# A change to a kernel

A Trainium2 kernel in Tile. Each change is traced through the code before it is run; then its result is given, and at the end why.

## The inputs

From the reference program:

~~~python
D_MODEL = 1024
BATCH = 1
SEQ = 128
DEPTH = 2
DEC_BATCH = 1
DEC_SEQ = 1024
PAST_LEN = 128
GRID_W = 64
EPS = 1e-6
ROPE_BASE = 10000.0
BLOCK = 128
NEG_INF = -1e30
D_RNN = 1024
RNN_BLOCKS = 8
RNN_BW = D_RNN // RNN_BLOCKS
CONV_W = 4
CONV_LEFT = (CONV_W - 1) // 2
LRU_C = 8.0
MLA_HEADS = 8
MLA_NOPE = 64
MLA_ROPE = 32
MLA_V = 64
Q_LORA = 384
KV_LORA = 256
MLA_WIDTH = MLA_HEADS * MLA_V
SWA_HEADS = 8
SWA_KV_HEADS = 2
SWA_GROUPS = SWA_HEADS // SWA_KV_HEADS
SWA_HD = 64
WINDOW = 128
SWA_WIDTH = SWA_HEADS * SWA_HD
N_BRANCH = 3
D_IN = (2 * D_RNN + Q_LORA + KV_LORA + MLA_ROPE + MLA_WIDTH
        + SWA_HEADS * SWA_HD + 2 * SWA_KV_HEADS * SWA_HD + SWA_WIDTH + N_BRANCH * D_MODEL)
kernel_name = "hybrid_flow_backbone_step"
~~~

The reference program's inputs, by name, type and shape:

~~~text
x_prompt: float32 [1, 128, 1024]
x_sample: float32 [1, 1024, 1024]
cache_mla_ckv: float32 [1, 2, 128, 256]
cache_mla_krope: float32 [1, 2, 128, 32]
cache_swa_k: float32 [1, 2, 128, 2, 64]
cache_swa_v: float32 [1, 2, 128, 2, 64]
state_rglru: float32 [1, 2, 2, 1024]
c: float32 [1, 1024]
c_ctx: float32 [1024]
w_mod: float32 [2, 1024, 3072]
b_mod: float32 [2, 3072]
g_norm: float32 [2, 1024]
w_in: float32 [2, 1024, 7584]
conv_w: float32 [2, 4, 1024]
conv_b: float32 [2, 1024]
lru_wa: float32 [2, 2, 8, 128, 128]
lru_ba: float32 [2, 2, 1024]
lru_wi: float32 [2, 2, 8, 128, 128]
lru_bi: float32 [2, 2, 1024]
lru_lam: float32 [2, 2, 1024]
mla_q_norm: float32 [2, 384]
mla_w_uq: float32 [2, 384, 768]
mla_kv_norm: float32 [2, 256]
mla_w_ukv: float32 [2, 256, 1024]
swa_sink: float32 [2, 8]
w_br_rnn: float32 [2, 1024, 1024]
w_br_mla: float32 [2, 512, 1024]
w_br_swa: float32 [2, 512, 1024]
w_out: float32 [2, 1024, 1024]
final_norm: float32 [1024]
~~~

## The kernel

This version passes the check below. Parts that the changes do not touch are left out, as marked.

~~~python
from contextlib import ExitStack
import numpy as np
import concourse.bass as bass
import concourse.tile as tile
from concourse import mybir
from concourse.masks import make_identity
F32 = mybir.dt.float32
F32R = mybir.dt.float32r
ACT = mybir.ActivationFunctionType
ALU = mybir.AluOpType
AX = mybir.AxisListType
PSUM = bass.MemoryType.PSUM
DRAM = bass.MemoryType.DRAM
P = 128
D = 1024
KT = 8
T = 1152
NL = 1024
NT = 9
CH = 384
NCH = 3
# ... lines 22 to 27 left out
R_QN, R_KN, R_SINK, R_N = 0, 384, 640, 648
# ... lines 29 to 35 left out
def _backbone(ctx, tc, nc, a, depth):
    def pool(name, bufs=1, side="left", space=None, stack=ctx):
        kw = {} if space is None else {"space": space}
        if space is None:
            kw["side"] = side
        return stack.enter_context(tc.tile_pool(name=name, bufs=bufs, reuse_waits="tile", **kw))
# ... lines 42 to 47 left out
    def split(hi, lo, src, hi_eng="act", lo_eng="dve"):
        if hi_eng == "act":
            nc.scalar.copy(out=hi, in_=src)
        elif hi_eng == "dve":
            nc.vector.tensor_copy(out=hi, in_=src)
        else:
            nc.gpsimd.tensor_copy(out=hi, in_=src)
        eng = nc.vector if lo_eng == "dve" else nc.gpsimd
        eng.tensor_tensor(out=lo, in0=src, in1=f(hi), op=ALU.subtract)
    def wload(src, nk, n, nm, lo_eng="pool", fp=None):
        wq, t, kk = (wp, "w", 8) if fp is None else (fp, "f", nk * n // P)
        hi = wq.tile([P, kk, P], F32R, tag=t + "h", name=f"wh_{nm}")
        lo = wq.tile([P, kk, P], F32R, tag=t + "l", name=f"wl_{nm}")
        def view(t):
            return t.rearrange("p k n -> p (k n)")[:, 0:nk * n].rearrange("p (k n) -> p k n", k=nk)
        raw = wp.tile([P, 8, P], F32, tag="wr", name=f"wr_{nm}", bufs=3)
        raw, hi, lo = view(raw), view(hi), view(lo)
        nc.sync.dma_start(out=raw, in_=src)
        split(hi, lo, raw, "act", lo_eng)
        return hi, lo
    def mm3(ps, terms):
        n = 0
        last = 3 * len(terms) - 1
        for (ah, al), (bh, bl) in terms:
            for x, y in ((ah, bh), (ah, bl), (al, bh)):
                nc.tensor.matmul(ps, x, y, start=n == 0, stop=n == last)
                n += 1
# ... lines 75 to 106 left out
    def prepare(l, fp):
# ... lines 108 to 114 left out
        def unit(c, q):
            direct = l == 0 and c < 4
            def setup():
                if direct:
                    w = fp.tile([P, 2, 512], F32, tag="wm", name=f"wm{c}_{q}", bufs=6)
                    nc.sync.dma_start(out=w, in_=a["w_mod"][l, c, q])
                    return w, None
                return wload(a["w_mod"][l, c, q], 2, 512, f"wm{l}_{c}_{q}", fp=st["fp"])
            def piece(w):
                wh, wl = w
                if q == 0:
                    st["ps"] = psd.tile([P, 512], F32, tag="d", name=f"mod{l}_{c}")
                ps = st["ps"]
                for k in range(2):
                    kk = 2 * q + k
                    if direct:
                        nc.tensor.matmul(ps[0:4, :], scf[:, kk, :], wh[:, k, :], start=kk == 0, stop=kk == 7)
                        continue
                    nc.tensor.matmul(ps[0:4, :], sc4[:, kk, :], wh[:, k, :], start=kk == 0, stop=False)
                    nc.tensor.matmul(ps[0:4, :], sc4[:, kk, :], wl[:, k, :], start=False, stop=kk == 7)
                if q < 3:
                    return
                mr = base.tile([4, 512], F32, tag="mr", name=f"mr{l}_{c}", bufs=1)
                nc.scalar.copy(out=mr, in_=ps[0:4, :])
                ps = psd.tile([P, 512], F32, tag="d", name=f"modT{l}_{c}")
                for i in range(4):
                    nc.tensor.transpose(ps[:, 4 * i:4 * i + 4], mr[:, i * P:(i + 1) * P], ident[0:4, 0:4])
                mo = base.tile([P, 4, 4], F32, tag="mo", name=f"mo{l}_{c}", bufs=2)
                nc.vector.tensor_copy(out=mo, in_=ps[:, 0:16].rearrange("p (a b) -> p a b", b=4))
                nc.vector.tensor_tensor(
                    out=mo[:, :, 0:2], in0=mo[:, :, 0:2],
                    in1=sv[:, V_BMOD + 4 * c:V_BMOD + 4 * c + 4].unsqueeze(2).to_broadcast([P, 4, 2]), op=ALU.add)
                nc.vector.tensor_tensor(out=mod[:, 4 * c:4 * c + 4], in0=mo[:, :, 0:2], in1=mo[:, :, 2:4], op=ALU.add)
                if c == 3:
                    nc.vector.scalar_tensor_tensor(
                        out=ga, in0=mod[:, 8:16, :], scalar=1.0,
                        in1=sv[:, V_G:V_G + 8].unsqueeze(2).to_broadcast([P, 8, 2]), op0=ALU.add, op1=ALU.mult)
            return setup, [piece]
        def decay():
            lam = sv[:, V_LAM:V_LAM + 16]
            na = base.tile([P, 16], F32, tag="sp", name=f"na{l}", bufs=6)
            nc.vector.scalar_tensor_tensor(out=na, in0=lam, scalar=-1.0, in1=lam, op0=ALU.mult, op1=ALU.min)
            ex = base.tile([P, 16], F32, tag="sp", name=f"ex{l}", bufs=6)
            nc.gpsimd.tensor_tensor(out=ex, in0=e_t, in1=na, op=ALU.pow)
            den = base.tile([P, 16], F32, tag="sp", name=f"den{l}", bufs=6)
            nc.vector.tensor_scalar(out=den, in0=ex, scalar1=2.0, scalar2=None, op0=ALU.add)
            nc.vector.reciprocal(out=den, in_=den)
            s = base.tile([P, 16], F32, tag="sp", name=f"s{l}", bufs=6)
            nc.vector.tensor_tensor(out=s, in0=ex, in1=den, op=ALU.mult)
            s2 = base.tile([P, 16], F32, tag="sp", name=f"s2{l}", bufs=6)
            nc.vector.tensor_tensor(out=s2, in0=s, in1=s, op=ALU.mult)
            acc = base.tile([P, 16], F32, tag="sp", name=f"acc{l}", bufs=6)
# ... lines 167 to 171 left out
            ng = base.tile([P, 16], F32, tag="sp", name=f"ng{l}", bufs=6)
# ... lines 173 to 176 left out
    def stream(units, ahead=1):
        ws = [u[0]() for u in units[0:ahead]]
        def run():
            for i, (_, pieces) in enumerate(units):
                w = ws.pop(0)
                for j, pc in enumerate(pieces):
                    if j == 0 and i + ahead < len(units):
                        ws.append(units[i + ahead][0]())
                    pc(w)
                    yield
        return run()
# ... lines 188 to 199 left out
        ps = pp.tile([P, 512], F32, tag=ptag, name=f"ss{nm}")
# ... lines 201 to 209 left out
    def rstd_cast(sp, pp, ptag, dg, nm):
        ps = pp.tile([P, 512], F32, tag=ptag, name=f"rb{nm}")
        for i in range(3):
            nc.tensor.matmul(ps[:, i * P:(i + 1) * P], ones, dg[:, i], start=True, stop=True)
        rs = sp.tile([P, CH], F32, tag="rs", name=f"rs{nm}", bufs=2)
        nc.scalar.copy(out=rs, in_=ps[:, 0:CH])
        return rs
    def make_h(sp, hp, xt, rs, c, L, nm):
        hh = hp.tile([P, KT, CH], F32R, tag=f"h{c}", name=f"hh{nm}")
        hl = hp.tile([P, KT, CH], F32R, tag=f"l{c}", name=f"hl{nm}")
        for k in range(KT):
            if rs is None:
                ht = xt[:, k]
            else:
                ht = sp.tile([P, CH], F32, tag="ht", name=f"ht{nm}_{k}", bufs=3)
                nc.vector.tensor_tensor(out=ht, in0=xt[:, k], in1=rs, op=ALU.mult)
            for s0, s1, w in segs(c):
                sc, sh = L["ga"][:, k, w:w + 1], L["mod"][:, k, w:w + 1]
                nc.scalar.activation(out=hh[:, k, s0:s1], in_=ht[:, s0:s1], func=ACT.Identity, scale=sc, bias=sh)
                nc.gpsimd.tensor_scalar(out=ht[:, s0:s1], in0=ht[:, s0:s1], scalar1=sc, scalar2=sh,
                                        op0=ALU.mult, op1=ALU.add)
            nc.vector.tensor_tensor(out=hl[:, k], in0=ht, in1=f(hh[:, k]), op=ALU.subtract)
        return hh, hl
    hst = ExitStack()
    hp = pool("hp0", side="right", stack=hst)
    H = []
    with ExitStack() as ist:
        sp = pool("init", bufs=2, stack=ist)
# ... lines 238 to 241 left out
        def norm_x(c):
# ... lines 243 to 245 left out
            rs = rstd_cast(sp, psi, "i", rstd_rows(sp, psi, "i", acc, f"i{c}"), f"i{c}")
# ... lines 247 to 250 left out
        for i, (setup, pieces) in enumerate(mod_units[:16]):
# ... lines 252 to 260 left out
    for l in range(depth):
# ... lines 262 to 266 left out
        sg_d = [dr.tile([P, T], F32, name=f"sg{l}_{m}") for m in range(24)]
        u_d = [dr.tile([P, T], F32, name=f"u{l}_{m}") for m in range(8)]
# ... lines 269 to 274 left out
        ys_d = dr.tile([P, 4, T], F32, name=f"ys{l}")
# ... lines 276 to 280 left out
        def in_unit(tag, m, evac, fp=None):
            def setup():
                return wload(a["w_fm"][l, m], KT, P, f"in{l}_{m}", fp=fp)
            def piece(c, w):
                wh, wl = w
                ps = psr.tile([P, 512], F32, tag=tag, name=f"in{l}_{m}_{c}")
                mm3(ps[:, 0:CH], [((wh[:, k], wl[:, k]), hchunk(k, c)) for k in range(KT)])
                evac(c, ps[:, 0:CH])
            return setup, [lambda w, c=c: piece(c, w) for c in range(NCH)]
        with ExitStack() as rst:
            fp = pool(f"fw{l}", bufs=2, stack=rst)
# ... lines 292 to 296 left out
            rows = tp.tile([P, R_N], F32, name=f"rows{l}")
# ... lines 298 to 305 left out
            def rnn_units(ft):
# ... lines 307 to 325 left out
                def ev_g(c, ps):
                    if c == 0:
                        r["gsil"] = rp.tile([P, T], F32, tag="gsil", name=f"gsil{l}_{ft}")
# ... lines 329 to 331 left out
                def gate(d, g, c, w):
# ... lines 333 to 341 left out
                    mm3(ps[:, 0:c1 - c0], [((gh[:, j], gl[:, j]), (xh[:, c0:c1], xl[:, c0:c1]))])
# ... lines 343 to 348 left out
                def scan():
# ... lines 350 to 355 left out
                    for d in range(2):
                        j = 8 * d + ft
                        nc.scalar.activation(out=rr[d], in_=rr[d], func=ACT.Exp, scale=L["m8"][:, j:j + 1])
                        nc.vector.scalar_tensor_tensor(out=rr[d], in0=rr[d], scalar=1.0, in1=tt[d], op0=ALU.add, op1=ALU.mult)
                        nc.vector.scalar_tensor_tensor(out=rr[d], in0=rr[d], scalar=-2.0, in1=tt[d], op0=ALU.add, op1=ALU.mult)
                        nc.vector.scalar_tensor_tensor(out=tt[d], in0=rr[d], scalar=2.0, in1=rr[d], op0=ALU.add, op1=ALU.mult)
                        nc.gpsimd.tensor_scalar(out=rr[d], in0=rr[d], scalar1=1.0, scalar2=1.0, op0=ALU.mult, op1=ALU.add)
                    for d in range(2):
                        nc.scalar.activation(out=tt[d], in_=tt[d], func=ACT.Sqrt, scale=-1.0, bias=tiny_t[:, 0:1])
                    for d in range(2):
                        nc.vector.tensor_tensor(out=ii[d], in0=ii[d], in1=tt[d], op=ALU.mult)
                        for s0, s1, ctxp in ((0, NL, False), (CTX, CTX + P, True)):
# ... lines 368 to 371 left out
                            nc.vector.tensor_tensor_scan(out=hv, data0=av, data1=uv, initial=init, op0=ALU.mult, op1=ALU.add)
                    nc.gpsimd.tensor_copy(out=rg[:, l, 0, ft:ft + 1], in_=tt[0][:, CTX + P - 1:CTX + P])
                    nc.gpsimd.tensor_copy(out=rg[:, l, 1, ft:ft + 1], in_=tt[1][:, CTX:CTX + 1])
                    nc.vector.tensor_tensor(out=tt[0][:, 0:CTX + P], in0=tt[0][:, 0:CTX + P], in1=tt[1][:, 0:CTX + P], op=ALU.add)
                    nc.vector.tensor_tensor(out=gsil[:, 0:NL], in0=gsil[:, 0:NL], in1=tt[0][:, 0:NL], op=ALU.mult)
                    nc.vector.tensor_tensor(out=gsil[:, NL:T], in0=gsil[:, NL:T], in1=tt[0][:, CTX:CTX + P], op=ALU.mult)
                    nc.sync.dma_start(out=yr_d[ft], in_=gsil)
                gates = [lambda w, z=(d, g, c): gate(*z, w) for d in range(2) for g in range(2) for c in range(NCH)]
                return [in_unit("a", ft, ev_x), in_unit("a", 8 + ft, ev_g),
                        (lambda: wload(a["w_lru"][l, ft], 4, P, f"lru{l}_{ft}"), gates)]
            def tm_unit(gi, evac):
                off, n = TM[gi]
                def setup():
                    wh = tp.tile([P, KT, 384], F32R, tag="twh", name=f"twh{l}_{gi}")
                    wl = tp.tile([P, KT, 384], F32R, tag="twl", name=f"twl{l}_{gi}")
                    for q in range(4):
                        h, lo = wh[:, 2 * q:2 * q + 2, 0:n], wl[:, 2 * q:2 * q + 2, 0:n]
                        raw = wp.tile([P, 8, P], F32, tag="wr", name=f"twr{l}_{gi}_{q}", bufs=3)
                        raw = raw.rearrange("p a b -> p (a b)")[:, 0:2 * n].rearrange("p (k n) -> p k n", k=2)
                        nc.sync.dma_start(out=raw, in_=a["w_tm"][l, :, 2 * q:2 * q + 2, off:off + n])
                        split(h, lo, raw, "act", "pool")
                    return wh, wl
                def piece(t, w):
                    wh, wl = w
                    ps = psr.tile([P, 512], F32, tag="b", name=f"tm{l}_{gi}_{t}")
                    mm3(ps[:, 0:n], [(htok(k, t), (wh[:, k, 0:n], wl[:, k, 0:n])) for k in range(KT)])
                    evac(t, ps[:, 0:n])
                return setup, [lambda w, t=t: piece(t, w) for t in range(NT)]
            def rms_row(ps, n, off, out, nm):
                ss = ep.tile([P, 1], F32, tag="ss", name=f"ss{nm}")
                nc.scalar.activation(out=out, in_=ps, func=ACT.Square, accum_out=ss)
                nc.gpsimd.tensor_scalar(out=ss, in0=ss, scalar1=1.0 / n, scalar2=EPS, op0=ALU.mult, op1=ALU.add)
                nc.gpsimd.tensor_tensor(out=ss, in0=ss, in1=mhalf, op=ALU.pow)
                nc.vector.scalar_tensor_tensor(out=out, in0=ps, scalar=ss, in1=rows[:, off:off + n],
# ... lines 406 to 419 left out
            def rope_rows(ps, nb, t, ct, st, out, nm):
# ... lines 421 to 431 left out
                nc.gpsimd.tensor_tensor(out=out, in0=out, in1=tmp[:, 0:nb * 64], op=ALU.add)
# ... lines 433 to 466 left out
            L["st"]["fp"] = mdp
            Ln, more, decay = prepare(l + 1, mdp) if l + 1 < depth else (None, [], None)
# ... lines 469 to 472 left out
            for i in range(5):
                fill.append(tm_unit(i, tms[i]))
                if i < 4:
                    fill.append(in_unit("b", 16 + i, ev_silu(gm_d[i]), fp))
                    fill.append(in_unit("b", 20 + i, ev_silu(gs_d[:, i]), fp))
            for m in range(24):
                fill.append(in_unit("b", 24 + m, ev_sig(sg_d[m]), fp))
            with tc.high_priority(offset=300):
                R = stream([u for ft in range(8) for u in rnn_units(ft)])
            F = stream(fill)
            G = stream(mod_units)
            count = [0]
            def filler():
                if next(F, G) is G:
                    return False
                count[0] += 1
                if count[0] % 4 == 0:
                    next(G, None)
                return True
            with tc.manual_schedule(engines={mybir.EngineType.PE}):
                for ft in range(8):
                    for i in range(18):
                        next(R)
# ... lines 496 to 503 left out
        hst.close()
        def merge(pp, tag, sp, name, nk, wsrc, ys, br, first, whole, store, ks=None):
            def unit(m):
                r = {}
                def setup():
                    return wload(wsrc[m], nk, P, f"{name}{l}_{m}")
                def load(tag, src, c):
                    if not whole:
                        t = sp.tile([P, CH], F32, tag=tag, name=f"{tag}{name}{l}_{m}_{c}")
                        nc.sync.dma_start(out=t, in_=src[:, c * CH:(c + 1) * CH])
                        return t
                    if c == 0:
                        r[tag] = sp.tile([P, T], F32, tag=tag, name=f"{tag}{name}{l}_{m}", bufs=2)
                        nc.sync.dma_start(out=r[tag], in_=src)
                    return r[tag][:, c * CH:(c + 1) * CH]
                def piece(c, w):
                    wh, wl = w
                    cs = slice(c * CH, (c + 1) * CH)
                    sg = load("msg", sg_d[8 * br + m], c)
                    uo = None if first else load("muo", u_d[m], c)
                    ps = pp.tile([P, 512], F32, tag=tag, name=f"mg{name}{l}_{m}_{c}")
                    mm3(ps[:, 0:CH], [((wh[:, k], wl[:, k]), (ys[k][0][:, cs], ys[k][1][:, cs])) for k in ks or range(nk)])
                    nc.vector.tensor_tensor(out=sg, in0=ps[:, 0:CH], in1=sg, op=ALU.mult)
                    if not first:
                        nc.gpsimd.tensor_tensor(out=sg, in0=sg, in1=uo, op=ALU.add)
                    if store is not None:
                        store(m, c, cs, sg)
                    elif not whole:
                        nc.sync.dma_start(out=u_d[m][:, cs], in_=sg)
# ... lines 533 to 539 stand in the diff
            sp = pool(f"yrs{l}", bufs=3, stack=mst)
            yp = pool(f"yrp{l}", stack=mst)
            ps6 = pool(f"ps6{l}", bufs=4, space=PSUM, stack=mst)
            ys = {k: (yp.tile([P, T], F32R, name=f"yh{l}_{k}"), yp.tile([P, T], F32R, name=f"yl{l}_{k}")) for k in range(8)}
            with ExitStack() as yst:
                yrw = pool(f"yraw{l}", bufs=4, stack=yst)
                with tc.high_priority(offset=1500):
                    for i, k in enumerate((2, 3, 4, 5, 6, 7, 0, 1)):
                        raw = yrw.tile([P, T], F32, tag="yr", name=f"yraw{l}_{k}")
                        nc.sync.dma_start(out=raw, in_=yr_d[k])
                        split(ys[k][0], ys[k][1], raw, "act", "pool" if i % 3 == 2 else "dve")
            pst = ExitStack()
            mprep = pool(f"mprep{l}", bufs=2, side="right", stack=pst)
            krt = mprep.tile([P, 8, 2, 32], F32, name=f"krt{l}", bufs=1)
            nc.sync.dma_start(out=krt, in_=a["rope_k"])
            cqh = mp.tile([P, 3, T], F32R, name=f"cqh{l}")
            cql = mp.tile([P, 3, T], F32R, name=f"cql{l}")
            ckh = mp.tile([P, 2, 1280], F32R, name=f"ckh{l}")
            ckl = mp.tile([P, 2, 1280], F32R, name=f"ckl{l}")
            def tr_group(n, dst_h, dst_l, srcs, nm):
                ps = psd.tile([P, 512], F32, tag="d", name=f"tr{nm}")
                for i, s in enumerate(srcs):
# ... lines 562 to 594 left out
            def kr_load():
# ... lines 596 to 603 left out
                nc.vector.tensor_tensor(out=kd[:, 0:8, 0, :], in0=kd[:, 0:8, 0, :], in1=kraw, op=ALU.add)
                for r in range(1, 4):
                    nc.vector.tensor_copy(out=kd[:, :, r, :], in_=kd[:, :, 0, :])
            def kr_part(g0):
# ... lines 608 to 610 left out
                cs = slice(g0 * P, (g0 + 2) * P)
                for lo in range(2):
                    for d in range(3):
                        rs = slice(64, 128) if d == 0 else slice(0, 64)
                        kh, kl = KK[d]
                        if lo == 0:
                            nc.scalar.copy(out=kh[rs, cs], in_=ps[rs, 0:256])
                        else:
                            nc.vector.tensor_tensor(out=kl[rs, cs], in0=ps[rs, 0:256], in1=f(kh[rs, cs]), op=ALU.subtract)
            def gen_k(p):
                wh, wl = wload(a["w_uk"][l, p], 2, P, f"uk{l}_{p}")
                def piece(c0, c1):
                    ps = psd.tile([P, 512], F32, tag="d", name=f"k{l}_{p}_{c0}")
                    n = c1 - c0
                    mm3(ps[:, 0:n], [((wh[:, k], wl[:, k]), (ckh[:, k, c0:c1], ckl[:, k, c0:c1])) for k in range(2)])
                    for d in range(2):
                        rs = slice(64 * d, 64 * d + 64)
                        kh, kl = kk_of(2 * p + d)
# ... lines 629 to 635 stand in the diff
            def parts():
                for g in groups:
                    for pc in g():
                        yield pc
            with tc.manual_schedule(engines={mybir.EngineType.PE}):
                pr = parts()
                for i, _ in enumerate(M):
                    if i >= 2:
                        for _ in range(1 if i < 18 else 2):
                            pc = next(pr, None)
                            if pc:
                                pc()
                for pc in pr:
                    pc()
            pst.close()
            mst.close()
            pss = pool(f"pss{l}", bufs=1, space=PSUM, stack=ast)
            SA, SB = (pss.tile([P, 1024], F32, name=f"s{x}{l}") for x in "ab")
            SM = pss.tile([P, 512], F32, name=f"sm{l}")
            pso = pool(f"pso{l}", bufs=1, space=PSUM, stack=ast)
            mq = pool(f"mlaq{l}", bufs=2, stack=ast)
            tab = mq.tile([P, 2, T], F32, name=f"tab{l}", bufs=1)
            nc.sync.dma_start(out=tab, in_=a["qtab"])
            st = {}
            def gen_q(h):
                wh, wl = wload(a["w_uq"][l, h], 3, P, f"uq{l}_{h}")
                qh = mq.tile([P, T], F32R, tag="qh", name=f"qh{l}_{h}")
                ql = mq.tile([P, T], F32R, tag="ql", name=f"ql{l}_{h}")
                st["Q", h] = (qh, ql)
                def piece(c):
                    cs = slice(c * CH, (c + 1) * CH)
                    ps = psd.tile([P, 512], F32, tag="d", name=f"q{l}_{h}_{c}")
                    mm3(ps[:, 0:CH], [((wh[:, k], wl[:, k]), (cqh[:, k, cs], cql[:, k, cs])) for k in range(3)])
                    qf = mq.tile([P, CH], F32, tag="qf", name=f"qf{l}_{h}_{c}")
                    nc.vector.tensor_tensor(out=qf, in0=ps[:, 0:CH], in1=tab[:, h % 2, cs], op=ALU.mult)
                    split(qh[:, cs], ql[:, cs], qf, "act", "pool")
                return [lambda c=c: piece(c) for c in range(NCH)]
            def gen_v(g):
                wh, wl = wload(a["w_uv"][l, g], 2, 256, f"uv{l}_{g}")
                st["V", g] = {}
                def piece(t):
                    ps = psd.tile([P, 512], F32, tag="d", name=f"v{l}_{g}_{t}")
                    cs = slice(t * P, (t + 1) * P)
                    mm3(ps[:, 0:256], [((ckh[:, k, cs], ckl[:, k, cs]), (wh[:, k], wl[:, k])) for k in range(2)])
                    v = mq.tile([P, 4, P], F32R, tag="v", name=f"v{l}_{g}_{t}", bufs=11)
                    p4 = ps[:, 0:256].rearrange("p (h e) -> p h e", e=64)
                    for d in range(2):
                        ho = 64 * d
                        nc.scalar.copy(out=v[:, d::2, ho:ho + 64], in_=p4[:, d::2, :])
                    for d in range(2):
                        ho, lo = 64 * d, 64 * (1 - d)
                        nc.vector.tensor_tensor(out=v[:, d::2, lo:lo + 64], in0=p4[:, d::2, :],
                                                in1=f(v[:, d::2, ho:ho + 64]), op=ALU.subtract)
                    st["V", g][t] = v
                return [lambda t=t: piece(t) for t in range(10)]
            def soft_pieces(u):
                h, pr = u
                kh, kl = kk_of(h)
                pts = [mq.tile([P, T], F32, tag="p", name=f"p{l}_{h}_{2 * pr + i}", bufs=4) for i in range(2)]
# ... lines 695 to 697 left out
                def scores(o, qt, k0, n):
                    Q = st["Q", h]
                    qs = slice(qt * P, (qt + 1) * P)
                    mm3(o, [((Q[0][:, qs], Q[1][:, qs]), (kh[:, k0:k0 + n], kl[:, k0:k0 + n]))])
                mxs = [mq.tile([P, 8], F32, tag="mx", name=f"mx{l}_{h}_{pr}_{i}", bufs=6) for i in range(3)]
                def rmax(i, e, S):
                    nc.vector.tensor_reduce(out=mxs[i][:, e:e + 1], in_=S, axis=AX.X, op=ALU.max, negate=True)
                def finish(i, Ss, first):
# ... lines 706 to 710 left out
                    for e in (range(len(Ss)) if first == 0 else (1, 0)):
                        S, k0 = Ss[e]
                        nc.scalar.activation(out=pts[i][:, k0:k0 + S.shape[-1]], in_=S, func=ACT.Exp, bias=m,
                                             accum_out=mx[:, 3 + e:4 + e])
                    if len(Ss) == 2:
                        nc.vector.tensor_tensor(out=mx[:, 3:4], in0=mx[:, 3:4], in1=mx[:, 4:5], op=ALU.add)
# ... lines 717 to 736 left out
                def ctx_part():
                    ps = psd.tile([P, 512], F32, tag="d", name=f"sx{l}_{h}")
                    scores(ps[:, 0:P], 8, T, P)
# ... lines 740 to 742 left out
            def attend_pieces(u):
# ... lines 744 to 748 left out
                cs = slice(pr * 256, pr * 256 + n)
                d = h % 2
                rs, ro = slice(64 * d, 64 * d + 64), slice(64 - 64 * d, 128 - 64 * d)
# ... lines 752 to 768 left out
                def pv(j):
                    if j == 0:
                        parts["O"] = pso.tile([P, 512], F32, tag="o", name=f"o{nm}")
                    O = parts["O"]
                    for i, k in enumerate((2 * j, 2 * j + 1)):
                        if k < 9:
                            for e, x in enumerate(parts[j]):
                                nc.tensor.matmul(O[:, 0:256], V[k][:, h % 4, :], x[:, 256 * i:256 * i + 256],
# ... lines 777 to 779 left out
                    if pr == 3:
                        for e, x in enumerate(parts[j]):
                            nc.tensor.matmul(O[:, 256:384], V[9][:, h % 4, :], x[:, 256:384], start=e == 0, stop=e == 1)
                    tmp = mq.tile([P, CH], F32, tag="ot", name=f"ot{nm}", bufs=1)
                    gt = mq.tile([P, CH], F32, tag="gt", name=f"gt{nm}")
                    nc.sync.dma_start(out=gt[rs, 0:n], in_=gm_d[h // 2][rs, cs])
                    nc.scalar.copy(out=tmp[rs, 0:n], in_=O[ro, 0:n])
                    yt = mq.tile([P, CH], F32, tag="y", name=f"y{nm}", bufs=1)
                    nc.vector.tensor_tensor(out=yt[rs, 0:n], in0=O[rs, 0:n], in1=tmp[rs, 0:n], op=ALU.add)
                    nc.gpsimd.tensor_tensor(out=yt[rs, 0:n], in0=yt[rs, 0:n], in1=gt[rs, 0:n], op=ALU.mult)
                    nc.sync.dma_start(out=ym_d[h // 2][rs, cs], in_=yt[rs, 0:n])
                return [lambda j=j: tr(j) for j in range(5)], [lambda j=j: pv(j) for j in range(5)]
            units = [(h, pr) for h in range(8) for pr in range(4)]
            with tc.manual_schedule(engines={mybir.EngineType.PE}):
# ... lines 794 to 798 left out
                for i, u in enumerate(units):
                    h, pr = u
                    S, C = soft_pieces(units[i + 1]) if i + 1 < len(units) else ([], [])
                    if pr == 0 and h < 7:
                        q = gen_q(h + 1)
                        k = gen_k((h + 1) // 2) if h % 2 else []
                        extra = [[q[j]] + k[j:j + 1] for j in range(3)]
                    E = extra.pop(0) if extra else []
                    E = C + E
                    W = gen_v(1) if u == (3, 3) else []
                    Tp, Vp = attend_pieces(u)
                    order = (S[0:2] + tail[0:1] + S[2:3] + tail[1:2] + Tp[0:1] + S[3:4] + Tp[1:2] + S[4:5] + Vp[0:1] + W[0:2] +
                             Tp[2:3] + S[5:6] + Vp[1:2] + W[2:4] + Tp[3:4] + E[0:1] + Vp[2:3] + W[4:6] + E[1:2] + Tp[4:5] + E[2:])
                    tail = Vp[3:]
                    if W or i + 1 == len(units):
                        order += tail + W[6:]
# ... lines 815 to 826 stand in the diff
            VV = swp.tile([P, 10, 2, P], F32R, name=f"sv{l}")
            snk = swp.tile([P, 8], F32, name=f"snk{l}")
            qt, soft = {}, {}
            def kv_src(t):
                if t == 8:
                    return a["c_k"][l], a["c_v"][l]
                s = kv_d[min(t, 8)]
                return s[:, 0:P], s[:, P:2 * P]
            def q_load(t):
                qr = sqa.tile([P, 8, 2, 64], F32, tag="qr", name=f"qr{l}_{t}")
                for i in range(2):
                    nc.sync.dma_start(out=qr[:, :, i, :], in_=qs_d[t].rearrange("p (h e) -> p h e", e=64))
                qt["raw", t] = qr
            def k_load(t0):
                kk = sqa.tile([P, 2, 2, 2, 64], F32, tag="kk", name=f"kk{l}_{t0}")
# ... lines 842 to 845 left out
            def v_load():
                vr = sqa.tile([P, 10, P], F32, tag="vr", name=f"vr{l}", bufs=1)
                nc.sync.dma_start(out=vr[:, 0:8], in_=kv_d[0:8].rearrange("t p e -> p t e")[:, :, P:2 * P])
                for t in (8, 9):
                    nc.sync.dma_start(out=vr[:, t], in_=kv_src(t)[1])
                for g in range(2):
                    nc.scalar.copy(out=VV[:, :, g, 64 * g:64 * g + 64], in_=vr[:, :, 64 * g:64 * g + 64])
                for g in range(2):
                    nc.vector.tensor_tensor(out=VV[:, :, g, 64 - 64 * g:128 - 64 * g], in0=vr[:, :, 64 * g:64 * g + 64],
                                            in1=f(VV[:, :, g, 64 * g:64 * g + 64]), op=ALU.subtract)
            def k_prep(t0):
# ... lines 857 to 862 left out
                cs = slice(t0 * P, (t0 + 2) * P)
                for g in range(2):
                    nc.scalar.copy(out=KH[g][:, cs], in_=ps[:, 256 * g:256 * g + 256])
                for g in range(2):
                    nc.vector.tensor_tensor(out=KL[g][0:64, cs], in0=ps[0:64, 256 * g:256 * g + 256], in1=f(KH[g][0:64, cs]),
                                            op=ALU.subtract)
            def q_prep(t, g):
                qr = qt["raw", t]
                q = sqa.tile([P, 512], F32R, tag="qt", name=f"qt{l}_{t}_{g}", bufs=5)
# ... lines 872 to 879 left out
            def s_soft(n, g):
# ... lines 881 to 886 left out
                for i, b in enumerate(blocks):
# ... lines 888 to 891 left out
                def head(j):
                    h = 4 * g + j
                    S = psw.tile([P, 512], F32, tag="s", name=f"ss{l}_{n}_{h}", bufs=3)
                    q = qt[n, g][:, j * P:(j + 1) * P]
                    for i, b, cnt in runs:
                        o = S[:, i * P:(i + cnt) * P]
                        ks = slice(b * P, (b + cnt) * P)
# ... lines 899 to 902 left out
                        for z, (ii, bb) in enumerate(msk):
                            nc.tensor.matmul(S[:, ii * P:(ii + 1) * P], ident_r, mask[:, 0 if bb == n - 1 else 1, :],
                                             start=False, stop=z == len(msk) - 1)
                    nc.vector.tensor_reduce(out=mx[:, 0, j:j + 1], in_=S[:, 0:w], axis=AX.X, op=ALU.max)
# ... lines 907 to 909 left out
                    nc.scalar.activation(out=pt[:, 0:w], in_=S[:, 0:w], func=ACT.Exp, bias=mx[:, 0, j:j + 1],
                                         accum_out=mx[:, 1, j:j + 1])
                    pts.append(pt)
                    if j == 3:
                        nc.vector.tensor_tensor(out=mx[:, 2], in0=snk[:, 4 * g:4 * g + 4], in1=mx[:, 0], op=ALU.add)
                        nc.scalar.activation(out=mx[:, 2], in_=mx[:, 2], func=ACT.Exp)
                        nc.vector.tensor_tensor(out=mx[:, 1], in0=mx[:, 1], in1=mx[:, 2], op=ALU.add)
# ... lines 917 to 921 left out
            def s_attend(n, g):
# ... lines 923 to 932 left out
                def tr(i):
# ... lines 934 to 938 left out
                    split(ph, pl, ps, "act", "dve")
                    parts[i] = (ph, pl)
                def pv(i):
                    if i == 0:
                        parts["O"] = psw.tile([P, 512], F32, tag="o", name=f"so{l}_{n}_{g}", bufs=1)
                    O = parts["O"]
                    ph, pl = parts[i]
                    nc.tensor.matmul(O, VV[:, blocks[i], g], ph, start=i == 0, stop=False)
                    nc.tensor.matmul(O, VV[:, blocks[i], g], pl, start=False, stop=i == nb - 1)
                    if i < nb - 1:
                        return
                    rs, ro = slice(64 * g, 64 * g + 64), slice(64 - 64 * g, 128 - 64 * g)
                    tmp = sq.tile([P, 512], F32, tag="ot", name=f"sot{l}_{n}_{g}", bufs=1)
                    nc.scalar.copy(out=tmp[rs], in_=O[ro])
                    nc.vector.tensor_tensor(out=yt[rs].rearrange("p a b -> p (a b)"), in0=O[rs], in1=tmp[rs], op=ALU.add)
                    if g == 1:
                        nc.gpsimd.tensor_tensor(out=yt, in0=yt, in1=gt, op=ALU.mult)
                        nc.sync.dma_start(out=ys_d[:, :, n * P:(n + 1) * P], in_=yt)
                return [lambda i=i: tr(i) for i in range(nb)], [lambda i=i: pv(i) for i in range(nb)]
            nc.sync.dma_start(out=snk, in_=a["rows"][l][:, R_SINK:R_SINK + 8])
            k_load(0)
            q_load(0)
            k_load(8)
            q_load(1)
            ym = []
            for k in range(4):
                yh = ymp.tile([P, T], F32R, name=f"ymh{l}_{k}")
                yl = ymp.tile([P, T], F32R, name=f"yml{l}_{k}")
                raw = sp.tile([P, T], F32, tag="yraw", name=f"ymraw{l}_{k}", bufs=2)
# ... lines 968 to 977 stand in the diff
                q_prep(0, 0)
                k_prep(8)
                k_load(2)
                q_prep(0, 1)
                k_load(4)
                for pc in s_soft(0, 0):
                    pc()
                k_prep(2)
                k_load(6)
                q_prep(1, 0)
                v_load()
                mg(2)
                k_prep(4)
# ... lines 991 to 995 left out
                mg(1)
                for i, (n, g) in enumerate(su):
                    S = s_soft(*su[i + 2]) if i + 2 < len(su) else []
                    Tp, Vp = s_attend(n, g)
                    Qp = [lambda z=su[i + 4]: q_prep(*z)] if i + 4 < len(su) else []
                    if Qp and g == 0:
                        q_load(su[i + 4][0])
                    m1 = [lambda: mg(1)]
                    m2 = [lambda i=i: mg(2 if i >= 12 else 1 if i % 4 == 0 else 0)]
                    order = (Tp[0:1] + S[0:1] + Tp[1:2] + S[1:2] + Vp[0:1] + Tp[2:3] + m1 + Vp[1:2] + S[2:3] +
                             Tp[3:4] + Vp[2:3] + Qp + S[3:4] + m2 + Vp[3:])
                    for pc in order:
                        pc()
# ... lines 1009 to 1018 stand in the diff
        fp = pool(f"fp{l}", stack=fst)
        last = l + 1 == depth
        if not last:
            xdr = dr.tile([P, KT, T], F32, name=f"x{l + 1}")
        fwp = pool(f"fwp{l}", bufs=2, stack=fst)
# ... lines 1024 to 1030 stand in the diff
            raw = ysp.tile([P, 4, CH], F32, tag="yr", name=f"ysraw{l}_{c}", bufs=1)
# ... lines 1032 to 1053 stand in the diff
            def piece(c, w):
                if m == 0:
                    xn[c] = fp.tile([P, KT, CH], F32, tag="xn", name=f"xn{l}_{c}", bufs=3)
                    nc.sync.dma_start(out=xn[c], in_=xsrc[:, :, c * CH:(c + 1) * CH])
                    acc[c] = fp.tile([P, CH], F32, tag="ssa", name=f"ssa{l}_{c}", bufs=2)
                ps = ps6.tile([P, 512], F32, tag="f", name=f"wo{l}_{m}_{c}")
                mm3(ps[:, 0:CH], [((w[0][:, k], w[1][:, k]), (UH[c][:, k], UL[c][:, k])) for k in range(KT)])
                x = xn[c][:, m]
                for s0, s1, w_ in segs(c):
                    nc.vector.scalar_tensor_tensor(out=x[:, s0:s1], in0=ps[:, s0:s1], scalar=L["mod"][:, 16 + m, w_:w_ + 1],
                                                   in1=x[:, s0:s1], op0=ALU.mult, op1=ALU.add)
                square(fp, acc[c], x, m, f"y{l}_{c}")
                if m == KT - 1 and not last:
                    nc.sync.dma_start(out=xdr[:, :, c * CH:(c + 1) * CH], in_=xn[c])
            return setup, [lambda w, c=c: piece(c, w) for c in chunks]
        def rows(c):
            acc[c] = rstd_rows(fp, ps6, "f", acc[c], f"y{l}_{c}")
# ... lines 1071 to 1095 stand in the diff
            rows(2)
            cast(2)
        fst.close()
        if last:
            hst.close()
        H = H2
        L = Ln
    nc.sync.dma_start(out=a["o_rg"], in_=rg)
def _tables():
    def tables(rot):
        rows = NL // 64
        row = np.repeat(np.arange(rows, dtype=np.float32), 64)
        col = np.tile(np.arange(64, dtype=np.float32), rows)
        half = rot // 2
# ... lines 1110 to 1116 left out
    cs, ss = tables(64)
    s = np.float32(96.0 ** -0.5)
    nope = np.full((64, T), s, np.float32)
    co = np.full((32, T), s, np.float32)
    si = np.zeros((32, T), np.float32)
    co[:, :NL] = cm.T * s
    si[:, :NL] = sm.T * s
    ev = np.concatenate([nope, co, si])
    od = np.concatenate([co, si, nope])
    qtab = np.ascontiguousarray(np.stack([ev, od], axis=1))
    rope_k = np.stack([cm.reshape(8, P, 32), sm.reshape(8, P, 32)], axis=2).transpose(1, 0, 2, 3)
    rope_s = np.stack([cs.reshape(8, P, 64), ss.reshape(8, P, 64)], axis=2).transpose(1, 0, 2, 3)
# ... lines 1129 to 1131 left out
    mask = np.stack([lowm, upm], axis=1)
    c = np.ascontiguousarray
    return {"qtab": c(qtab), "rope_k": c(rope_k), "rope_s": c(rope_s), "mask": c(mask)}
def _layout(i):
# ... lines 1136 to 1138 left out
    out = {"x": c(x.T.reshape(KT, P, T).transpose(1, 0, 2))}
# ... lines 1140 to 1142 left out
    out["cond"] = c(np.stack([vec(i["c"][0]), vec(i["c_ctx"])], axis=-1))
# ... lines 1144 to 1156 left out
    out["w_tm"] = c(tmw.reshape(dep, KT, P, 1440).transpose(0, 2, 1, 3))
    lru = np.stack([i["lru_wa"], i["lru_wi"]], axis=2)
# ... lines 1159 to 1163 left out
    uqp = np.stack([ev[:, :, :, h] if h % 2 == 0 else od[:, :, :, h] for h in range(8)], axis=1)
# ... lines 1165 to 1168 left out
    out["w_br_rnn"] = mt(i["w_br_rnn"])
    out["w_br_mla"] = mt(i["w_br_mla"])
    out["w_br_swa"] = mt(i["w_br_swa"][:, perm, :])
# ... lines 1172 to 1180 left out
    rows = np.concatenate([i["mla_q_norm"], i["mla_kv_norm"], i["swa_sink"]], axis=1)
    out["rows"] = c(np.broadcast_to(rows[:, None, :], (dep, P, R_N)))
# ... lines 1183 to 1189 left out
def kernel(**inputs):
# ... lines 1191 to 1201 left out
    for name, shape in (("o_y", (P, KT, T)), ("o_ckv", (dep, P, 256)), ("o_kr", (dep, P, 32)), ("o_k", (dep, P, P)),
# ... lines 1203 to 1207 left out
    y = r["o_y"].transpose(2, 1, 0).reshape(T, D)
# ... lines 1209 to 1212 left out
~~~

## The check

Each version is built for the chip and then run in the instruction-level simulator with its race detector on. The run must end, and the outputs must be finite and agree with the reference within bounds. A version can fail by a data race, a semaphore race, a deadlock, NaN or inf, wrong values, a read of memory that it has not written, or a refusal by the build. The simulator fills memory that was never written with NaN and refuses most reads of bytes that still belong to an earlier tile. Tile gives a tile its slot at its first write; tiles of one tag take their slots in the order in which the code first writes them, while other ready work may be reordered; a deadlock over slots is found when the kernel is built. The race detector takes semaphore waits and drains, with what follows from them, as order. Queue order serves between TensorE's matmuls and transposes, except in the row-tile case below; on another engine it does not order a compute instruction's write after an earlier compute instruction's read, whatever the distance. It also counts as data races, when nothing orders them, two engines on one PSUM bank and 32-partition quadrant, reads included; two matmuls from different row tiles of one tiling mode into one bank and quadrant; and two Pool instructions in which different Q7 cores both read or both write the same 16 partitions, the cores being counted from each operand's start partition. A wait on an engine's compute instruction covers its earlier compute instructions. Most reads of SBUF or PSUM bytes last written under another tensor's name are refused, padding included.

## Change 1, to the kernel above

~~~diff
--- before.py
+++ after.py
@@ -533,7 +533,7 @@
                     elif c == NCH - 1:
                         nc.sync.dma_start(out=u_d[m], in_=r["msg"])
                 return setup, [lambda w, c=c: piece(c, w) for c in range(NCH)]
-            return stream([unit(m) for m in range(8)])
+            return [unit(m) for m in range(8)]
         with ExitStack() as ast:
             mp = pool(f"mla{l}", side="right", stack=ast)
             mst = ExitStack()
@@ -629,7 +629,7 @@
                         nc.scalar.copy(out=kh[rs, c0:c1], in_=ps[rs, 0:n])
                         nc.vector.tensor_tensor(out=kl[rs, c0:c1], in0=ps[rs, 0:n], in1=f(kh[rs, c0:c1]), op=ALU.subtract)
                 return [lambda c=c: piece(*c) for c in ((0, 512), (512, 1024), (1024, 1280))]
-            M = merge(ps6, "b", sp, "rnn", 8, a["w_br_rnn"][l], ys, 0, True, False, None, (2, 3, 4, 5, 6, 7, 0, 1))
+            M = stream(merge(ps6, "b", sp, "rnn", 8, a["w_br_rnn"][l], ys, 0, True, False, None, (2, 3, 4, 5, 6, 7, 0, 1)))
             groups = ([lambda g=g: ck_part(g) for g in range(0, 10, 2)] + [lambda: (kr_load(), [])[1]] +
                       [lambda g=g: cq_part(g) for g in range(0, NT, 3)] +
                       [lambda: [lambda g=g: kr_part(g) for g in range(0, 10, 2)], lambda: gen_k(0)])
@@ -815,12 +815,34 @@
                         tail = []
                     for pc in order:
                         pc()
+        hps, ysw = [None] * NCH, [None] * NCH
+        UH, UL = [None] * NCH, [None] * NCH
+        def open_u(c):
+            UH[c] = hps[c].tile([P, KT, CH], F32R, tag=f"h{c}", name=f"uh{l}_{c}")
+            UL[c] = hps[c].tile([P, KT, CH], F32R, tag=f"l{c}", name=f"ul{l}_{c}")
+        def swa_unit(m, c, pp, tag, sp, wide, fw):
+            def setup():
+                return wload(a["w_br_swa"][l, m], 4, P, f"swa{l}_{m}_{c}", "dve" if fw else "pool", fw)
+            def piece(w):
+                cs = slice(c * CH, (c + 1) * CH)
+                sg = sp.tile([P, wide], F32, tag="msg", name=f"msgs{l}_{m}_{c}")[:, 0:CH]
+                nc.sync.dma_start(out=sg, in_=sg_d[16 + m][:, cs])
+                uo = sp.tile([P, wide], F32, tag="muo", name=f"muos{l}_{m}_{c}")[:, 0:CH]
+                nc.sync.dma_start(out=uo, in_=u_d[m][:, cs])
+                ps = pp.tile([P, 512], F32, tag=tag, name=f"mgs{l}_{m}_{c}")
+                yh, yl = ysw[c]
+                mm3(ps[:, 0:CH], [((w[0][:, k], w[1][:, k]), (yh[:, k], yl[:, k])) for k in range(4)])
+                nc.vector.tensor_tensor(out=sg, in0=ps[:, 0:CH], in1=sg, op=ALU.mult)
+                nc.gpsimd.tensor_tensor(out=sg, in0=sg, in1=uo, op=ALU.add)
+                split(UH[c][:, m], UL[c][:, m], sg, "act", "dve")
+            return setup, [piece]
         with ExitStack() as sst:
-            ymp = pool(f"ymp{l}", side="right", stack=sst)
-            sp = pool(f"mgs{l}", bufs=2, side="right", stack=sst)
+            yst = ExitStack()
+            ymp = pool(f"ymp{l}", side="right", stack=yst)
             sqa = pool(f"swaa{l}", bufs=2, stack=sst)
             swp = pool(f"swa{l}", stack=sst)
             sq = pool(f"swaq{l}", bufs=2, stack=sst)
+            sp = pool(f"mgs{l}", bufs=2, stack=sst)
             psw = pool(f"psw{l}", bufs=2, space=PSUM, stack=sst)
             KH = [swp.tile([P, 1280], F32R, name=f"skh{l}_{g}") for g in range(2)]
             KL = [swp.tile([P, 1280], F32R, name=f"skl{l}_{g}") for g in range(2)]
@@ -968,10 +990,29 @@
                 nc.sync.dma_start(out=raw, in_=ym_d[k])
                 split(yh, yl, raw, "act", "pool" if k % 2 else "dve")
                 ym.append((yh, yl))
-            M = merge(psw, "m", sp, "mla", 4, a["w_br_mla"][l], ym, 1, False, True, None)
+            def turn():
+                yst.close()
+                hps[0] = pool(f"ha{l + 1}", side="right", stack=hst)
+                open_u(0)
+                ysa = pool(f"ysa{l}", bufs=1, side="right", stack=sst)
+                yh = ysa.tile([P, 4, CH], F32R, name=f"ysah{l}")
+                yl = ysa.tile([P, 4, CH], F32R, name=f"ysal{l}")
+                for i in range(2):
+                    raw = sqa.tile([P, 10, P], F32, tag="vr", name=f"ysar{l}_{i}", bufs=1)
+                    raw = raw.rearrange("p a b -> p (a b)")[:, 0:2 * CH].rearrange("p (k n) -> p k n", k=2)
+                    nc.sync.dma_start(out=raw, in_=ys_d[:, 2 * i:2 * i + 2, 0:CH])
+                    split(yh[:, 2 * i:2 * i + 2], yl[:, 2 * i:2 * i + 2], raw, "act", "pool")
+                ysw[0] = yh, yl
+            hst = ExitStack()
+            M = stream(merge(psw, "m", sp, "mla", 4, a["w_br_mla"][l], ym, 1, False, True, None) +
+                       [swa_unit(m, 0, psw, "m", sp, T, None) for m in range(8)])
+            mc = [0]
             def mg(n):
                 for _ in range(n):
                     next(M, None)
+                    mc[0] += 1
+                    if mc[0] == 24:
+                        turn()
             su = [(n, g) for n in range(NT) for g in range(2)]
             with tc.manual_schedule(engines={mybir.EngineType.PE}):
                 k_prep(0)
@@ -1009,10 +1050,9 @@
                 mg(24)
         mod_units = []
         fst = ExitStack()
-        hst = ExitStack()
-        hp = pool(f"hp{l + 1}", side="right", stack=hst)
-        UH = [hp.tile([P, KT, CH], F32R, tag=f"h{c}", name=f"uh{l}_{c}") for c in range(NCH)]
-        UL = [hp.tile([P, KT, CH], F32R, tag=f"l{c}", name=f"ul{l}_{c}") for c in range(NCH)]
+        hps[1] = hps[2] = pool(f"hb{l + 1}", side="right", stack=hst)
+        for c in (1, 2):
+            open_u(c)
         ps6 = pool(f"psf{l}", bufs=6, space=PSUM, stack=fst)
         ysp = pool(f"ysp{l}", bufs=2, stack=fst)
         sp = pool(f"sws{l}", bufs=3, stack=fst)
@@ -1024,7 +1064,6 @@
         H2 = [None] * NCH
         xn = [None] * NCH
         acc = [None] * NCH
-        ysw = [None] * NCH
         def load_y(c):
             yh = ysp.tile([P, 4, CH], F32R, tag="yh", name=f"ysh{l}_{c}")
             yl = ysp.tile([P, 4, CH], F32R, tag="yl", name=f"ysl{l}_{c}")
@@ -1032,22 +1071,6 @@
             nc.sync.dma_start(out=raw, in_=ys_d[:, :, c * CH:(c + 1) * CH])
             split(yh, yl, raw, "act", "dve")
             ysw[c] = yh, yl
-        def swa_unit(m, chunks):
-            def setup():
-                return wload(a["w_br_swa"][l, m], 4, P, f"swa{l}_{m}_{chunks[0]}", "dve", fwp if len(chunks) == 1 else None)
-            def piece(c, w):
-                cs = slice(c * CH, (c + 1) * CH)
-                sg = sp.tile([P, CH], F32, tag="msg", name=f"msgs{l}_{m}_{c}")
-                nc.sync.dma_start(out=sg, in_=sg_d[16 + m][:, cs])
-                uo = sp.tile([P, CH], F32, tag="muo", name=f"muos{l}_{m}_{c}")
-                nc.sync.dma_start(out=uo, in_=u_d[m][:, cs])
-                ps = ps6.tile([P, 512], F32, tag="f", name=f"mgs{l}_{m}_{c}")
-                yh, yl = ysw[c]
-                mm3(ps[:, 0:CH], [((w[0][:, k], w[1][:, k]), (yh[:, k], yl[:, k])) for k in range(4)])
-                nc.vector.tensor_tensor(out=sg, in0=ps[:, 0:CH], in1=sg, op=ALU.mult)
-                nc.gpsimd.tensor_tensor(out=sg, in0=sg, in1=uo, op=ALU.add)
-                split(UH[c][:, m], UL[c][:, m], sg, "act", "dve")
-            return setup, [lambda w, c=c: piece(c, w) for c in chunks]
         def out_unit(m, chunks):
             def setup():
                 return wload(a["w_out"][l, m], KT, P, f"wo{l}_{m}_{chunks[0]}")
@@ -1071,25 +1094,22 @@
         def cast(c):
             rs = rstd_cast(fp, ps6, "f", acc[c], f"y{l}_{c}")
             if not last:
-                H2[c] = make_h(fp, hp, xn[c], rs, c, Ln, f"h{l}_{c}")
+                H2[c] = make_h(fp, hps[c], xn[c], rs, c, Ln, f"h{l}_{c}")
                 return
             for k in range(KT):
                 nc.vector.scalar_tensor_tensor(out=xn[c][:, k], in0=xn[c][:, k], scalar=fn[:, k:k + 1], in1=rs,
                                                op0=ALU.mult, op1=ALU.mult)
                 if k % 4 == 3:
                     nc.sync.dma_start(out=a["o_y"][:, k - 3:k + 1, c * CH:(c + 1) * CH], in_=xn[c][:, k - 3:k + 1])
-        load_y(0)
-        load_y(1)
         with tc.manual_schedule(engines={mybir.EngineType.PE}):
-            S = None
-            seq = [swa_unit(m, (0, 1)) for m in range(8)] + [out_unit(m, (c,)) for c in range(NCH) for m in range(8)]
-            for i, _ in enumerate(stream(seq)):
-                if i == 15:
-                    load_y(2)
-                    S = stream([swa_unit(m, (2,)) for m in range(8)])
-                if i >= 17:
+            O = stream([out_unit(m, (c,)) for c in range(NCH) for m in range(8)])
+            load_y(1)
+            load_y(2)
+            S = stream([swa_unit(m, c, ps6, "f", sp, CH, fwp) for c in (1, 2) for m in range(8)])
+            for i, _ in enumerate(O):
+                if i:
                     next(S, None)
-                for z, fn_ in ((24, rows), (27, cast)):
+                for z, fn_ in ((8, rows), (11, cast)):
                     for c in range(2):
                         if i == z + 8 * c:
                             fn_(c)
~~~

### Trace

1. The diff, in order.
- `merge` returns a list of units, no longer a stream.
- The rnn `M` is wrapped in `stream(...)` at its call.
- New `hps`, `ysw`, `UH`, `UL`, `open_u`, and a single-chunk `swa_unit(m, c, pp, tag, sp, wide, fw)`: tags `msg`, `muo`, a PSUM tag, and writes of `UH[c][:, m]` and `UL[c][:, m]`.
- `ymp` goes to its own stack `yst`; `sp` moves to the left side.
- `turn()` closes `yst`, opens `ha` and `ysa` on the right, and loads chunk 0 of `ys_d` through tag `vr`. `M` gains 8 swa units, and `mg` counts to 24.
- `hb` is opened for chunks 1 and 2; the old `hp` and the old up-front `UH`/`UL` go.
- The old `ysw` and old `swa_unit` go.
- `make_h` takes `hps[c]`. The final loop is now `O` over `out_unit`s alone, with `S` holding the swa units of chunks 1 and 2.

2. `merge` and the rnn wrapper. Could any caller get a list where it iterates a stream? The two printed callers are the rnn one, wrapped in `stream`, and the mla one, wrapped with the swa units appended. Wrapping at the call runs the first `setup` at the same place as before. Closed.

3. When does `turn` run? `M` has 8 × 3 = 24 mla pieces, then 8 swa pieces. Printed calls before the loop are `mg(2)` and `mg(1)`, 3 pieces, with lines 991 to 995 left out. In the loop `m1` gives 1 per trip, and `m2` gives 1 at i = 0, 4, 8 and 2 from i = 12. The count goes 3, then 5 after i = 0, 10 after i = 4, 18 after i = 11, 21 after i = 12 and 24 after i = 13, so `turn` runs there if the unseen lines add none. Piece 24 is the last mla piece. `swa_unit(0)`'s `setup` runs earlier, at the first piece of mla unit 7, and touches only the `wp` pool with `fw` None. Its piece is number 25, after `ysw[0]` and `UH[0]` exist. The rest follow by i = 16, so the trailing `mg(24)` finds none left.

4. Is `ys_d[:, :, 0:384]` written when `turn` reads it? Columns 0 to 383 are tokens n = 0, 1, 2, stored by `nc.sync.dma_start(out=ys_d[:, :, n * P:(n + 1) * P], in_=yt)` at g = 1, thus by i = 5. Trip 13 is later, and even a few extra pieces in the unseen lines would not bring it before i = 5. Tile draws the DMA dependence. `u_d[m]` is stored at `c == NCH - 1` of mla unit m, before any swa piece loads it. Closed.

5. Pools and bytes. `ymp` held 4 × 2 × 1152 × 4 = 36864 bytes. `ha` takes 2 × 8 × 384 × 4 = 24576 and `ysa` 2 × 4 × 384 × 4 = 12288, together 36864, so the right side does not grow. `sp` only changes side. `ysa` lies above `ha` and is closed by `sst` before `hb` is opened, so the right-hand stack stays in order. `ha` and `hb` together equal the old `hp`, 73728 bytes. The tag `vr` slot of 5120 bytes per partition holds the raw view of 2 × 384 × 4 = 3072 bytes, fully written by its DMA before `split` reads it. In the swa pieces `[:, 0:CH]` is both loaded and read, so no padding is read. No space fault shows.

6. Engines of the new operands. The Pool subtract in `split(..., "act", "pool")` reads and writes SBUF only. In `swa_unit`, VectorE reads one PSUM input, and Pool reads `sg` and `uo` in SBUF. The PSUM page of the Trainium skill bars GpSimd from PSUM, and that bar is kept. Legal.

7. The final loop. `O` has 24 units of one piece each, chunk outermost: i = 0..7 are chunk 0, i = 8..15 chunk 1, i = 16..23 chunk 2. `stream` runs `pc(w)` and then yields, so the body for i follows piece i. Rows fire at 8 and 16, casts at 11 and 19: each after its chunk's last piece (i = 7 and 15), so the reuse of tags `h{c}` by `make_h` follows the readers in the code. Chunk 0 was filled by the 8 swa pieces in `M`. Closed for chunk 0.

8. Is chunk 1 complete before out piece 8? The producer is `S`, in the order c = 1, m = 0..7, then c = 2. It advances only at `if i: next(S, None)`.
- i = 0: no advance.
- i = 1: m = 0 of chunk 1.
- i = 2: m = 1.
- i = 7: m = 6.

Seven pieces have then been emitted. The generator next runs out piece 8, whose `mm3(ps[:, 0:CH], [... (UH[c][:, k], UL[c][:, k])) for k in range(KT)])` with c = 1 reads k = 0..7. `UH[1][:, 7]` and `UL[1][:, 7]` are written by `split(UH[c][:, m], UL[c][:, m], sg, "act", "dve")` for m = 7, which comes only in the body for i = 8, after that piece.

9. Does another writer or another advance close this? `open_u` only makes tiles. `load_y` writes `ysw`. `S`'s eager part runs one `setup`, a weight load, never a piece. No other `next(S` appears in the hunk, which prints the loop up to the rows and casts. The old loop loaded `S` at i = 15 and had 15 advances, i = 17 to 31, before chunk 2's first piece at i = 32; the new pacing leaves 7 for 8 pieces. Tile derives dependences from code order, so the matmul gets no read-after-write edge on slice 7, only the later write gets an edge behind the read. The manual schedule also keeps the TensorE order.

10. The same count at chunk 2: before out piece 16 the advances at i = 1..15 make 15 pieces, so m = 7 of chunk 2 is missing again.

11. What does the early read meet? The slot of `UH[1]` exists from its first write at m = 0, but the 384 columns of k = 7 hold either fill or bytes of right-side tiles closed earlier, such as `ysa` or `mla` data. Nothing under the name `uh{l}_1` has been written there. The simulator refuses bytes of another tile, and never-written bytes would be fill.

12. Weighing. The moved pools, `turn` and the shared `vr` slot close. The short pacing of `S` is met on every schedule, first in layer 0 at out piece 8. The forecast is a refused read of `UH[1][:, 7]`, unwritten under its own name, ahead of any effect on values.

Verdict before the run: it reads memory that it has not written, or goes out of bounds (chance of passing: 4 in 100).

### Result

The version read memory that it had not written, or went out of bounds.

~~~text
RuntimeError: Attempt to read data for sbuf tensor uh0_1_15939 (id: 1841) accessed memory that's potentially conflicting with
  - ymraw0_2_13328 (line 989, 
~~~

## Trying a fix

Step 8 found this fault: the refused tensor `uh0_1` is `UH[1]` of layer 0, whose k = 7 slice out piece 8 reads unwritten; `ymraw0_2` is the earlier owner of those bytes. The message is cut after line 989. Step 10's chunk 2 shortage has the same cure.

~~~diff
--- before.py
+++ after.py
@@ -1108,6 +1108,5 @@
             S = stream([swa_unit(m, c, ps6, "f", sp, CH, fwp) for c in (1, 2) for m in range(8)])
             for i, _ in enumerate(O):
-                if i:
-                    next(S, None)
+                next(S, None)
                 for z, fn_ in ((8, rows), (11, cast)):
                     for c in range(2):
~~~

Advances at i = 0 to 7 now emit all eight chunk 1 pieces before out piece 8, and i = 8 to 15 emit chunk 2's before out piece 16. `load_y(1)` still precedes the first advance, and no tile or pool is added, so space is unchanged. The weight loads interleave one trip earlier in tag `wr`, a small slot risk. A race in the reused right-side pools, hidden by the stop, weighs more. Chance of passing: 86 in 100.

The patched version passed the check.

The run confirms that dropping `if i:` lets the simulator accept chunks 1 and 2; the patched version was not run on a chip. The patch cures the fault and gives up no part of the change, only the idle first trip of `S`. By the same count, one `next(S, None)` ahead of the loop, with `if i:` kept, would also do (not run). The race that the forecast feared in the reused pools did not show. The chunk 2 shortage was not run alone.

## Why change 1 failed

The deciding rule, that most reads of bytes last written under another tensor's name are refused, comes from the message and the check. Tile takes its dependences from code order, so a writer emitted after its reader cannot feed it.

Before the change, one stream held all 16 swa pieces of chunks 0 and 1 ahead of every out piece, and chunk 2 had 15 advances for its 8 pieces. A chip would be harmed too (not run): the matmul would take leftover bytes as operand, and the code orders no writer ahead of it.

The trace in hindsight. The trace's forecast was right, and step 8 decided it. The second shortage, in step 10, fifteen advances for sixteen pieces, recounts; the patched version does not have it.

Step 11 is false in "bytes of right-side tiles closed earlier, such as `ysa` or `mla` data": the printed conflict is a `yraw` tile of `sp`, which the diff opens without `side="right"`, so it lies on the left.

Step 3 leaned on left-out lines for the exact trip of `turn`. The patched version settles the doubts over `turn`, the pool moves and `vr` for the simulator only.

To carry over. When a change feeds one generator's tiles to another through paced `next` calls, count the producer pieces emitted before the first consumer of each chunk, remembering that the consumer's piece runs before the loop body of its own trip.
